# A change to a kernel

A Trainium2 kernel in raw Bass. Each change is traced through the code before it is run; then its result is given, and at the end why.

## The inputs

From the reference program:

~~~python
D_MODEL = 1024
BATCH = 1
SEQ = 1024
DEPTH = 1
DEC_BATCH = 8
DEC_SEQ = 8
PAST_LEN = 4096
PAGE_SIZE = 128
D_MIX = D_MODEL
D_ATTN = D_MIX // 2
D_CONV = D_MIX - D_ATTN
HEAD_DIM = 64
N_HEADS = D_ATTN // HEAD_DIM
N_IDX_HEADS = 8
IDX_DIM = 32
TOPK_MAX = 256
CONV_WIDTH = 3
D_FF = 4 * D_MODEL
N_BUCKETS = 32
MAX_DISTANCE = 128
Q_BLOCK = 128
EPS = 1e-6
ATTN_SCALE = HEAD_DIM ** -0.5
INDEX_SCALE = (IDX_DIM ** -0.5) * (N_IDX_HEADS ** -0.5)
SPLITS = (D_ATTN, D_ATTN, D_ATTN,
          N_IDX_HEADS * IDX_DIM, IDX_DIM,
          N_IDX_HEADS,
          D_CONV, D_CONV, D_CONV)
D_IN = sum(SPLITS)
kernel_name = "hymba_dsa_shortconv_decode_step"
_drawn_inputs = setup_inputs
def setup_inputs(seed: int = 0) -> dict:
    key = jax.random.key(seed)
    ks = jax.random.split(key, 20)
    n_pages = PAST_LEN // PAGE_SIZE
    in_use = DEC_BATCH * n_pages
    n_phys = in_use + max(1, in_use // 4)
    f32 = jnp.float32
    nrm = lambda k, shape, s=1.0: (jax.random.normal(k, shape, f32) * s)
    page_table = jax.random.permutation(ks[0], n_phys)[:in_use].reshape(DEC_BATCH, n_pages).astype(jnp.int32)
    return {
        "x_prompt": nrm(ks[1], (BATCH, SEQ, D_MODEL)),
        "x_sample": nrm(ks[2], (DEC_BATCH, DEC_SEQ, D_MODEL)),
        "cache_k": nrm(ks[3], (DEPTH, n_phys, PAGE_SIZE, N_HEADS, HEAD_DIM)),
        "cache_v": nrm(ks[4], (DEPTH, n_phys, PAGE_SIZE, N_HEADS, HEAD_DIM)),
        "cache_kidx": nrm(ks[5], (DEPTH, n_phys, PAGE_SIZE, IDX_DIM)),
        "state_conv": nrm(ks[6], (DEPTH, DEC_BATCH, CONV_WIDTH - 1, D_CONV)),
        "page_table": page_table,
        "rel_bias": nrm(ks[7], (N_BUCKETS, N_HEADS), 0.5),
        "g_mix": 1.0 + nrm(ks[8], (DEPTH, D_MODEL), 0.01),
        "w_in": nrm(ks[9], (DEPTH, D_MODEL, D_IN), D_MODEL ** -0.5),
        "conv_w": nrm(ks[10], (DEPTH, CONV_WIDTH, D_CONV), CONV_WIDTH ** -0.5),
        "w_out": nrm(ks[11], (DEPTH, D_MIX, D_MODEL), D_MIX ** -0.5),
        "g_mlp": 1.0 + nrm(ks[12], (DEPTH, D_MODEL), 0.01),
        "w_up": nrm(ks[13], (DEPTH, D_MODEL, D_FF), D_MODEL ** -0.5),
        "w_down": nrm(ks[14], (DEPTH, D_FF, D_MODEL), D_FF ** -0.5),
        "g_final": 1.0 + nrm(ks[15], (D_MODEL,), 0.01),
    }
def setup_inputs(seed=0):
    import zlib
    import numpy as np
    out = dict(_drawn_inputs(seed))
    spreads = {}
    factors = {}
    for name, (base, spread) in spreads.items():
        noise = np.random.default_rng([zlib.crc32(name.encode()), seed]).standard_normal(out[name].shape)
        drawn = base * np.exp(spread * noise) if base else spread * noise
        out[name] = __import__('jax').numpy.asarray(drawn.astype(out[name].dtype))
    for name, factor in factors.items():
        out[name] = (out[name] * factor).astype(out[name].dtype)
    return out
~~~

## The kernel

This version passes the check below. Parts that the changes do not touch are left out, as marked.

~~~python
from contextlib import ExitStack
import numpy as np
import concourse.bass as bass
from concourse import mybir
from concourse.alu_op_type import AluOpType as ALU
ACT = mybir.ActivationFunctionType
F32 = mybir.dt.float32
F32R = mybir.dt.float32r
I32 = mybir.dt.int32
BF16 = mybir.dt.bfloat16
U16 = mybir.dt.uint16
U8 = mybir.dt.uint8
AX = mybir.AxisListType.X
ds = bass.ds
P = 128
D = 1024
KT = D // P
SEQ = 1024
NB = SEQ // P
DB, DS = 8, 8
SMP = DB * DS
TOK = SEQ + SMP
PAST, PAGE = 4096, 128
NPG = PAST // PAGE
NPAIR = NPG // 2
H, HD = 8, 64
IH, ID = 8, 32
DA = H * HD
DC = D - DA
FF = 4 * D
TOPK = 256
NBUCK, MAXDIST = 32, 128
EPS = 1e-6
SCALE_Q = HD ** -0.5
SCALE_I = (ID ** -0.5) * (IH ** -0.5)
NEG = -1e30
LOW = -3.4028234663852886e38
TILES = [(t * P, min(P, TOK - t * P)) for t in range((TOK + P - 1) // P)]
NT = len(TILES)
CH = [(0, 384), (384, 384), (768, TOK - 768)]
CW = 384
C_Q, C_K, C_V, C_QI = 0, DA, 2 * DA, 3 * DA
C_KI = C_QI + IH * ID
C_BG = C_KI + ID + IH
C_CG, C_H = C_BG + DC, C_BG + 2 * DC
NIDX = ID + IH
DIN = C_H + DC
FIRST = TOPK // P
SEGW = [(i + 1) * P for i in range(FIRST, NB)]
NEWC = 2 * NPG * P // 4
SEGW.append(NEWC + SMP)
NSEG = len(SEGW)
SEGO = [sum(SEGW[:s]) for s in range(NSEG)]
SMPSEG = NSEG - 1
SCW = sum(SEGW)
TIEBITS = 13
R_GMIX, R_GMLP, R_GFIN, R_CW, R_ST = 0, KT, 2 * KT, 3 * KT, 3 * KT + 3 * (DC // P)
NROWS = R_ST + DB * 2 * (DC // P)
XW, LIMIT = KT * TOK, 52712
SBUF_BASE = 16512
K_ID, K_ONE, K_FREE, K_M01, K_NF, K_CAUS, K_SQ = 0, 128, 256, 384, 448, 512, 768
KW = 784
def build_constants():
# ... lines 64 to 75 left out
    one = np.uint16(0x3F80)
# ... lines 77 to 81 left out
    def bucket(dist):
        n = np.maximum(dist, 0)
        half = NBUCK // 2
        nf = np.maximum(n, 1).astype(np.float32)
        large = half + (np.log(nf / np.float32(half)) / np.float32(math.log(MAXDIST / half))
                        * np.float32(NBUCK - half)).astype(np.int32)
        return np.where(n < half, n, np.minimum(large, NBUCK - 1))
# ... lines 89 to 105 left out
    rank[:64, NEWC:] = PAST + DS - (PAST + np.arange(SMP) % DS)[None, :]
    sel = np.zeros((P, DB, P), np.float32)
    for b in range(DB):
        sel[r, b, (r // 64) * 64 + b * 8 + r % 8] = 1.0
    ints = np.zeros((P, 64), np.int32)
    ints[:, :31] = 1 << (30 - np.arange(31))
    return {"c_main": c, "c_ohp": ohp, "c_ohs": ohs.reshape(NBUCK, -1), "c_rank": rank.astype(np.uint16),
            "c_sel": sel.reshape(P, -1), "c_seld": seld.reshape(P, -1), "c_bd": own_head.astype(np.uint16), "c_ints": ints,
            "c_tie": np.broadcast_to(2.0 ** (TIEBITS - 1 - np.arange(16, dtype=np.float32)), (P, 16)).copy()}
UNITS = []
for t in range(NT + 1):
    if t < NT:
        UNITS.append(("idx", t, "dve"))
    if t:
        UNITS.append(("kit", t - 1, "dve"))
# ... lines 121 to 134 left out
NFIRST = next(u for u, x in enumerate(UNITS) if x[0] == "v")
UPOS = {(k, x): u for u, (k, x, _) in enumerate(UNITS)}
UCNT = []
# ... lines 138 to 141 left out
NPB = 6
LAST_OF_SLAB = {2: ("k", NT - 1), 3: ("q", (3, 2)), 4: ("bg", (0, 2)), 5: ("bg", (1, 2))}
VLAG = 10
LGN = NB * H
NSTEP = LGN + VLAG + 1
NTILE = DB * NPAIR
STEP_MAX = {H * (b + 1): b for b in range(DB)}
STEP_SUM = {H * (b + 1) + 2: b for b in range(DB)}
STEP_OUT = {H * (b + 1) + VLAG: b for b in range(DB)}
# ... lines 151 to 154 left out
STEP_MASK = {H * (s + FIRST - 1) + 1 + part: (s, part) for s in range(NB - FIRST) for part in range(5)}
STEP_ROW = {H * (i + 1) + 1: i for i in range(NB)}
STEP_TURN = {H * (i + 1) + 2: i for i in range(NB)}
def build(nc, a, outs):
    ctx = ExitStack()
    with ctx:
        def sem(name):
            return ctx.enter_context(nc.semaphore(name))
        def at(name, lo, n, dtype=F32):
            return nc.alloc_sbuf_tensor_at(name, [P, n], dtype, offset=SBUF_BASE + 4 * lo).ap()
        x_region = at("x_region", 0, XW)
        arena = at("arena", XW, LIMIT - XW)
        params = at("params", LIMIT, NROWS + CW)
        def span(lo, hi):
            assert hi <= XW or XW <= lo
            return x_region[:, lo:hi] if hi <= XW else arena[:, lo - XW:hi - XW]
        psum = ctx.enter_context(nc.psum_tensor("psum", [P, 8, 512], F32))
        btab = nc.dram_tensor("bias_scratch", [H, P, 383], F32).ap()
        wscr = nc.dram_tensor("wi_scratch", [SMP, IH], F32).ap()
        top = [0]
        def place(n, at=None):
            if at is None:
                at = top[0]
                top[0] += n
            return span(at, at + n), at
        def v3(ap, **k):
            return ap.rearrange("p (a b) -> p a b", **k)
        xT_, XAT = place(KT * TOK)
# ... lines 183 to 187 left out
        const, _ = place(KW)
# ... lines 189 to 191 left out
        ints_, _ = place(64)
        ints = ints_.bitcast(I32)
        tieb, _ = place(16)
        sq_, SQAT = place(2 * CW)
        sq = v3(sq_, a=2)
        kiw_, _ = place(NT * NIDX)
        kiw = v3(kiw_, a=NT)
        wis_, _ = place(NT * IH)
        wis = v3(wis_, a=NT)
        bS_, _ = place(192)
        rbd, _ = place(8)
        rb31, _ = place(8)
        cnt2, _ = place(8)
        pgidx_, _ = place(2)
        pgidx = pgidx_.bitcast(I32)
        small, _ = place(64)
# ... lines 208 to 213 left out
        ptb_, _ = place(DB * NPG)
        ptb = ptb_.bitcast(I32)
# ... lines 216 to 218 left out
        dst_, _ = place(32)
        rs8_, _ = place(16)
        rs8 = v3(rs8_, a=2)
        rinv8, _ = place(8)
        ulast_, _ = place(4 * 18)
# ... lines 224 to 226 left out
        V_, VAT = place(NT * DA)
        V = v3(V_, a=NT)
        QIAT = top[0]
# ... lines 230 to 233 left out
        slab, _ = place(2 * KT * 512)
        slab = slab.rearrange("p (s k c) -> p s k c", s=2, k=KT)
        uw = 2 + SEQ + DB * (2 + DS)
        ubuf, _ = place(uw)
        usm = ubuf[:, 2 + SEQ:uw].rearrange("p (b t) -> p b t", b=DB)
        top[0] = W0 + 10240
        HR = (top[0] + 7) // 8 * 8 - 8 - 2 * CW
# ... lines 241 to 243 left out
        ohp, _ = place(383, VAT + 1024)
        btsb, _ = place(383, VAT + 1408)
        ohs, _ = place(3072, KTAT)
        RQ_, _ = place(512, KTAT + 3072)
        RQ = RQ_.rearrange("p (q h r) -> p q h r", q=DS, h=H)
        kx, _ = place(4096, MIXAT)
        kiTc_, _ = place(4096, MIXAT + 4096)
        kiTc = v3(kiTc_, a=32)
        QiBD_, _ = place(2048, KTAT)
        QiBD = QiBD_.rearrange("p (b k h q) -> p b k h q", b=DB, k=4, h=IH)
        WB_, _ = place(1024, KTAT + 2048)
        WB = v3(WB_, a=DB)
        SEL_, _ = place(1024, KTAT + 3072)
        SEL = v3(SEL_, a=DB)
        wcol, _ = place(8, KTAT + 4096)
        def up8(x):
            return (x + 7) // 8 * 8
# ... lines 261 to 266 left out
        qdec_, _ = place(1024, MIXAT + 6656)
# ... lines 268 to 270 left out
        urow_, _ = place(512, KRAT)
        SC, SCAT = place(SCW, XAT)
# ... lines 273 to 276 left out
        RANK = span(QIAT, QIAT + 1056).bitcast(U16)
        TZ = span(QIAT + 1056, QIAT + 2112).bitcast(U16)
        cum = span(NTAT + 8192, NTAT + 8704).bitcast(U16)
        TM = span(QIAT, QIAT + 1056).bitcast(BF16)
        QB_, _ = place(2048, QIAT + 1056)
        QB = QB_.rearrange("p (b a c) -> p b a c", b=DB, a=4)
        pr_, _ = place(2048, W0)
        prob = v3(pr_, a=2)
        pT_, _ = place(2048, W0 + 2048)
        probT = pT_.rearrange("p (s k q) -> p s k q", s=2, k=NB)
        mnear_, _ = place(2048, W0 + 4096)
        mnear = mnear_.rearrange("p (h c) -> p h c", h=H)
        nbias_, _ = place(2048, W0 + 6144)
        nbias = nbias_.rearrange("p (h c) -> p h c", h=H)
        arow, _ = place(512, KRAT)
        rings = [place(4096, NTAT + 4096 * k)[0].rearrange("p (s k d) -> p s k d", s=4, k=2) for k in range(2)]
        kring, vring = rings
        KTb_, _ = place(2048, W0 + 8192)
        KTb = KTb_.rearrange("p (s a k) -> p s a k", s=4, a=4)
        LW = NPAIR * P + SMP
        L_, LAT = place(2 * LW, XAT + SEGO[SMPSEG])
        L = v3(L_, a=2)
# ... lines 299 to 303 left out
        PTd_, _ = place(2 * 384, SQAT)
        PTd = v3(PTd_, a=2)
        od, _ = place(DA // 2, NTAT + 8192)
# ... lines 307 to 310 left out
        def split(name, n, hi_at, lo_at, a):
            hi = at(name + "_hi", hi_at, n, F32R)
            lo = at(name + "_lo", lo_at, n, F32R)
            full = at(name + "_full", lo_at, n)
            return v3(hi, a=a), v3(lo, a=a), v3(full, a=a)
        HW_ = 4 * CW
        hrelu = v3(at("hrelu", HR, 2 * CW), a=2)
        MB = (KTAT + 7) // 8 * 8
# ... lines 319 to 324 left out
        def bank(b):
            return psum[:, b, :]
        const_in, rows_in, ptab_in, pgidx_in = sem("const_in"), sem("rows_in"), sem("ptab_in"), sem("pgidx_in")
# ... lines 328 to 330 left out
        norm_ready, pj_ready, pj_act, pj_dve = sem("norm_ready"), sem("pj_ready"), sem("pj_act"), sem("pj_dve")
# ... lines 332 to 338 left out
        si_sum, sc_out, rank_in, sel_done = sem("si_sum"), sem("sc_out"), sem("rank_in"), sem("sel_done")
        rbd_ready, bt_ready = sem("rbd_ready"), sem("bt_ready")
        bt_sb, bt_out, nbias_in, bs_ready = sem("bt_sb"), sem("bt_out"), sem("nbias_in"), sem("bs_ready")
        bs_done, mnear_ready, lg_ready, lg_max = sem("bs_done"), sem("mnear_ready"), sem("lg_ready"), sem("lg_max")
# ... lines 343 to 346 left out
        qb_ready, k_used, v_used, kt_ready = sem("qb_ready"), sem("k_used"), sem("v_used"), sem("kt_ready")
        kt_act, kt_dve, folded, l_done = sem("kt_act"), sem("kt_dve"), sem("folded"), sem("l_done")
        exp_done = sem("exp_done")
        wout_in, x2_turned, x2_dve, x2_act = sem("wout_in"), sem("x2_turned"), sem("x2_dve"), sem("x2_act")
        wup_in, wdn_in, wo_ready, wo_done = sem("wup_in"), sem("wdn_in"), sem("wo_ready"), sem("wo_done")
        up_ready, h_ready, dn_ready, y_done = sem("up_ready"), sem("h_ready"), sem("dn_ready"), sem("y_done")
        wup_hi, wup_lo, wdn_hi, wdn_lo, h_act = sem("wup_hi"), sem("wup_lo"), sem("wdn_hi"), sem("wdn_lo"), sem("h_act")
        pool_turns, qb_zero = sem("pool_turns"), sem("qb_zero")
        y_turned, up_relu, yr_act, yr_dve = sem("y_turned"), sem("up_relu"), sem("yr_act"), sem("yr_dve")
        x_in = [sem(f"x_in{t}") for t in range(NT)]
        x2_in = [sem(f"x2_in{t}") for t in range(NT)]
        slab_in = [sem(f"slab_in{n}") for n in range(8)]
        kring_in = [sem(f"kring_in{s}") for s in range(4)]
        vring_in = [sem(f"vring_in{s}") for s in range(4)]
# ... lines 361 to 371 left out
        def rows_of(big, smp, t):
            o, w = TILES[t]
            return big[o:o + w, :] if t < NB else smp
        kp = outs[2].rearrange("l b s h d -> (l b s) (h d)")
        vp = outs[3].rearrange("l b s h d -> (l b s) (h d)")
        kip = outs[4].rearrange("l b s d -> (l b s) d")
        cp = outs[5].rearrange("l b s d -> (l b s) d")
        ks = outs[6].rearrange("l b s h d -> (l b s) (h d)")
        vs = outs[7].rearrange("l b s h d -> (l b s) (h d)")
        kis = outs[8].rearrange("l b s d -> (l b s) d")
        cs = outs[9].rearrange("l b s d -> (l b s) d")
        ck = a["cache_k"].rearrange("l n (r k) h d -> (l n) r (k h d)", k=2)
        cv = a["cache_v"].rearrange("l n (r k) h d -> (l n) r (k h d)", k=2)
        cki = a["cache_kidx"].rearrange("l n r d -> (l n) (r d)")
        NIX = (NB - FIRST + 1) * IH
        ptc, tot = [], 0
        for n in range(LGN):
            ptc.append(tot)
            tot += 1 if n // H < 4 else 2
# ... lines 391 to 393 left out
        def stat_bank(r, c):
            return c if r == 0 else 6 + c % 2
        GROUP = [(kind, c, j) for kind, c in (("up", 0), ("up", 1), ("down", 0), ("up", 2), ("down", 1), ("down", 2))
                 for j in range(4 if kind == "up" else KT)]
        GCNT = [sum(x[0] == kind for x in GROUP[:u]) for u, (kind, _, _) in enumerate(GROUP)]
        @block.sync
        def _(sp):
# ... lines 401 to 403 left out
            for r0, src in ((R_GMIX, a["g_mix"].rearrange("l (r c) -> (l r) c", c=P)),
# ... lines 405 to 407 left out
                            (R_ST, a["state_conv"].rearrange("l b s (r c) -> (l b s r) c", c=P))):
                sp.dma_start(krow_[r0:r0 + src.shape[0], 0:P], src).then_inc(rows_in, 16)
            for t in range(2, NT):
                sp.dma_start(xrow[t][0:TILES[t][1], :], rows_of(xp, xs, t)).then_inc(x_in[t], 16)
            sp.dma_start(ptb, a["page_table"].rearrange("b g -> (b g)").rearrange("(o n) -> o n", o=1)
                         .broadcast_to([P, DB * NPG])).then_inc(ptab_in, 16)
            sp.dma_start(pgidx, a["page_table"].rearrange("b g -> (b g)").rearrange("(c p) -> p c", p=P), allow_slow_non_contiguous=True).then_inc(pgidx_in, 16)
            sp.dma_start(rbd[0:NBUCK, :], a["rel_bias"]).then_inc(rb_in, 16)
            sp.dma_start(rb31[0:NBUCK, :], a["rel_bias"][NBUCK - 1:NBUCK, :].broadcast_to([NBUCK, H])).then_inc(rb_in, 16)
            sp.dma_start(ohp[0:NBUCK, :], a["c_ohp"]).then_inc(ohp_in, 16)
            sp.dma_start(ohs[0:NBUCK, :], a["c_ohs"]).then_inc(ohs_in, 16)
            sp.dma_start(ints, a["c_ints"]).then_inc(ptab_in, 16)
            sp.dma_start(tieb, a["c_tie"]).then_inc(ptab_in, 16)
            def load_slab(n):
                if n == 0:
                    sp.dma_start(slab[:, 0, :, 0:IH * ID + NIDX], w_in_v[:, :, C_QI:C_QI + IH * ID + NIDX]).then_inc(slab_in[0], 16)
                elif n < 4:
                    c0 = (C_V, C_K, C_Q)[n - 1]
                    sp.dma_start(slab[:, n % 2, :, :], w_in_v[:, :, c0:c0 + 512]).then_inc(slab_in[n], 16)
                else:
                    for g, c0 in enumerate((C_CG, C_H, C_BG)):
                        c0 += (n - 4) * P
                        sp.dma_start(slab[:, n % 2, :, g * P:(g + 1) * P], w_in_v[:, :, c0:c0 + P]).then_inc(slab_in[n], 16)
            load_slab(0)
            load_slab(1)
            sp.wait_ge(bt_sb, 1)
            sp.dma_start(btab, btsb[0:H, :].rearrange("h (o c) -> h o c", o=1).broadcast_to([H, P, 383])).then_inc(bt_out, 16)
            sp.wait_ge(wi_ready, 1)
            sp.dma_start(wscr, wis[0:SMP, NT - 1, :]).then_inc(wi_out, 16)
# ... lines 437 to 439 left out
            for k in range(2):
                for h in range(IH):
                    sp.dma_start(wcol[k * 64 + h * 8:k * 64 + h * 8 + 8, :],
                                 wscr[:, h].rearrange("(b q) -> q b", b=DB), allow_slow_non_contiguous=True).then_inc(wi_in, 16)
            sp.wait_ge(pj_ready, NFIRST)
            load_slab(2)
            sp.wait_ge(pj_ready, UPOS[("v", NT - 1)] + 1)
            load_slab(3)
            sp.wait_ge(si_sum, 32)
            sp.dma_start(RANK, a["c_rank"]).then_inc(rank_in, 16)
            for n in range(4, 8):
                sp.wait_ge(pj_ready, UPOS[LAST_OF_SLAB[n - 2]] + 1)
                load_slab(n)
            sp.dma_start(own_head_u, a["c_bd"]).then_inc(seld_in, 16)
            sp.wait_ge(kst[1], 16 * 4)
            sp.dma_start(seld_u, a["c_seld"]).then_inc(seld_in, 16)
            sp.wait_ge(pj_ready, len(UNITS))
            sp.wait_ge(bt_out, 16)
            sp.dma_start(nbias, bass.AP(btab.tensor, P - 1, [[382, P], [383 * P, H], [1, 2 * P]])).then_inc(nbias_in, 16)
            sp.wait_ge(ptab_in, 48)
            def pages(i, src, ring, ring_in, used):
                _, ids = nc.values_load_multi_w_load_instructions(
                    ptb[0:1, ds(i * 8, 8)], engines=[mybir.EngineType.SP], min_val=0, max_val=src.shape[0] - 1,
                    skip_runtime_bounds_check_because="the page table holds indices of physical pages")
                for s in range(4):
                    sp.wait_ge(used, i * 4 + s + 1)
                    for g in range(2):
                        sp.dma_start(ring[64 * g:64 * g + 64, s, :, :],
                                     src[ds(ids[2 * s + g], 1), :, :].rearrange("o r (k d) -> (o r) k d", k=2)).then_inc(ring_in[s], 16)
            with sp.Fori(0, VLAG // 2) as i:
                pages(i, ck, kring, kring_in, k_used)
            with sp.Fori(VLAG // 2, LGN // 2) as i:
                pages(i, ck, kring, kring_in, k_used)
                pages(i - VLAG // 2, cv, vring, vring_in, v_used)
            with sp.Fori(LGN // 2, LGN // 2 + 2) as i:
                pages(i - VLAG // 2, cv, vring, vring_in, v_used)
            sp.wait_ge(pv_done, LGN)
            sp.wait_ge(kt_used, NTILE)
            for t in range(NT):
                sp.dma_start(xrow2[t][0:TILES[t][1], :], rows_of(xp, xs, t)).then_inc(x2_in[t], 16)
            with sp.Fori(LGN // 2 + 2, NSTEP // 2) as i:
                pages(i - VLAG // 2, cv, vring, vring_in, v_used)
            sp.dma_start(wout, w_out_v).then_inc(wout_in, 16)
            sp.wait_ge(x2_turned, 2 * NT)
            sp.dma_start(wu_full, w_up_v[:, :, 0:512]).then_inc(wup_in, 16)
            sp.wait_ge(wo_ready, 3 * KT)
            sp.dma_start(wd_full, w_dn_v[:, 0:4, :]).then_inc(wdn_in, 16)
            with sp.Fori(1, 8) as g:
                sp.wait_ge(up_ready, g * 12)
                sp.dma_start(wu_full, w_up_v[:, :, ds(g * 512, 512)]).then_inc(wup_in, 16)
                sp.wait_ge(dn_ready, g * 24)
                sp.dma_start(wd_full, w_dn_v[:, ds(g * 4, 4), :]).then_inc(wdn_in, 16)
            for t in range(NT):
                sp.wait_ge(yr_act, t + 1)
# ... lines 494 to 498 left out
        def _(pool):
            def store_k(t):
                pool.wait_ge(pj_act, UCNT[UPOS[("k", t)]])
                pool.dma_start(rows_of(kp, ks, t), krow[0:TILES[t][1], t % 2, :]).then_inc(kst[t % 2], 16)
            pool.wait_ge(pgidx_in, 16)
            pool.wait_ge(x_turned, 2 * NT)
            pool.indirect_dma_start(kx, None, cki, bass.IndirectOffsetOnAxis(ap=pgidx[:, 0:1], axis=0)).then_inc(kx_in, 16)
            pool.wait_ge(idx_act, NT)
            for t in range(NT):
# ... lines 508 to 513 left out
            pool.wait_ge(kx_turned, 8)
            pool.indirect_dma_start(kx, None, cki, bass.IndirectOffsetOnAxis(ap=pgidx[:, 1:2], axis=0)).then_inc(kx_in, 16)
            for t in range(NT):
                pool.wait_ge(pj_act, UCNT[UPOS[("v", t)]])
                pool.dma_start(rows_of(vp, vs, t), V[0:TILES[t][1], t, :]).then_inc(vst, 16)
            for t in range(NT):
                store_k(t)
            pool.wait_ge(sel_done, 1)
            pool.memset(QB_, 0.0).then_inc(qb_zero, 1)
            pool.wait_ge(urow_ready, 1)
            pool.dma_start(cp, urow_[0:2, :]).then_inc(ust, 16)
            pool.dma_start(cs, urow_[2:18, :]).then_inc(ust, 16)
            pool.wait_ge(nbias_in, 16)
            for i in range(NB):
                c0 = P if i == 0 else 0
                if i >= FIRST:
                    pool.wait_ge(sel_done, i - FIRST + 2)
                m = (const[:, K_CAUS + c0:K_CAUS + 2 * P] if i < FIRST
                     else seg[i - FIRST][:, (i - 1) * P:(i + 1) * P])
                for h in range(H):
                    if i:
                        pool.wait_ge(lg_max, H * (i - 1) + h + 1)
                    pool.tensor_tensor(mnear[:, h, c0:2 * P], nbias[:, h, c0:2 * P], m, ALU.add).then_inc(mnear_ready, 1)
            with pool.Fori(0, 8) as g:
                pool.wait_ge(wup_hi, g + 1)
                pool.sem_inc(pool_turns, 1)
                pool.tensor_tensor(wu_lo, wu_full, wu_hi, ALU.subtract).then_inc(wup_lo, 1)
                pool.wait_ge(wdn_in, g * 16 + 16)
                pool.sem_inc(pool_turns, 1)
# ... lines 543 to 552 left out
        def _(act):
            def rms(r, c):
                o, w = CH[c]
                for k in range(KT):
                    n = 24 * r + 8 * c + k
                    if n >= 2:
                        act.wait_ge(sq_used, n - 1)
                    act.activation(sq[:, n % 2, 0:w], xT[:, k, o:o + w], ACT.Square).then_inc(sq_ready, 1)
                act.wait_ge(sq_used, 24 * r + 8 * c + 8)
                if 3 * r + c >= 1:
                    act.wait_ge(norm_ready, 3 * r + c)
                act.activation(root[:, 0:w], psum[:, stat_bank(r, c), 0:w], ACT.Sqrt, bias=eps, scale=1.0 / D).then_inc(root_ready, 1)
# ... lines 565 to 573 left out
            def unit(u):
                kind, x, e = UNITS[u]
                b = bank(u % NPB)
                if kind == "idx":
                    act.wait_ge(pj_ready, u + 1)
                    w = TILES[x][1]
                    ins = act.activation(kiw[0:w, x, :], b[0:w, IH * ID:IH * ID + NIDX], ACT.Copy)
                    if x >= FIRST:
                        if x >= FIRST + 2:
                            act.wait_ge(pj_ready, UPOS[("qt", (x - 2, 1))] + 1)
                        q = b[0:w, 0:IH * ID].rearrange("p (h o d) -> p h o d", h=IH, o=1)
                        ins = act.activation(qrep[0:w, x % 2, :, 0:2, :], q.broadcast_to([w, IH, 2, ID]), ACT.Copy)
# ... lines 586 to 589 left out
                if e != "act":
                    return
                act.wait_ge(pj_ready, u + 1)
                if kind == "qt":
                    t, g = x
# ... lines 595 to 649 left out
            def kt_evac(m):
                act.wait_ge(kt_ready, m + 1)
                if m >= 2:
                    act.wait_ge(kt_used, m - 1)
                act.activation(KTb[:, (2 * m) % 4, :, :], bank(4).rearrange("p (a b) -> p a b", a=4), ACT.Copy).then_inc(kt_act, 1)
# ... lines 655 to 689 left out
            def up_weights(g):
                act.wait_ge(wup_in, g * 16 + 16)
                act.activation(wu_hi, wu_full, ACT.Copy).then_inc(wup_hi, 1)
# ... lines 693 to 729 left out
        def _(pe):
            def rms(r, c):
                o, w = CH[c]
                if r and c == 2:
                    pe.wait_ge(root_ready, 3 * r + 1)
                for k in range(KT):
                    n = 24 * r + 8 * c + k
                    pe.wait_ge(sq_ready, n + 1)
                    pe.matmul(psum[:, stat_bank(r, c), 0:w], ones, sq[:, n % 2, 0:w], start=(k == 0), stop=(k == KT - 1)).then_inc(sq_used, 1)
# ... lines 739 to 768 left out
            def unit(u):
# ... lines 770 to 810 left out
                else:
# ... lines 812 to 821 left out
                    for k in range(KT):
                        i = pe.matmul(b[:, 0:w], slab[:, s, k, col:col + P], nT[:, k, o:o + w], start=(k == 0), stop=(k == KT - 1))
                i.then_inc(pj_ready, 1)
            for u in range(NFIRST):
                unit(u)
# ... lines 827 to 841 left out
            for half in range(2):
                pe.wait_ge(kx_in, 16 * (half + 1))
                for g in range(8):
                    q = 8 * half + g
# ... lines 846 to 850 left out
                    i.then_inc(kx_turned, 1)
                pe.wait_ge(kc_act, 4 * (half + 1))
                pe.wait_ge(kc_dve, 4 * (half + 1))
                def sums(n):
                    pe.wait_ge(si_relu, n + 1)
                    pe.matmul(bank(n % 4), WB[:, n // 4, :], relu[:, n % 2, :], start=(n < 4), stop=(n >= 28),
                              skip_group_check=True).then_inc(si_sum, 1)
# ... lines 858 to 875 left out
            pe.wait_ge(urow_ready, 1)
            pe.wait_ge(sel_done, 1)
            pe.wait_ge(seld_in, 32)
            pe.wait_ge(qb_ready, 1)
            bank6, bank2 = [None], [None]
            def k_turn(m):
                s = m % 4
                pe.wait_ge(kring_in[s], 32 * (m // 4 + 1))
                for kk in range(2):
                    if m:
                        pe.wait_ge((kt_act, kt_dve)[kk], m)
                    for k in range(4):
                        i = pe.transpose(bank(4 + kk)[:, k * P:(k + 1) * P], kring[:, s, kk, k * P:(k + 1) * P], ident)
                    i.then_inc((kt_ready, k_used)[kk], 1)
            def k_masks(n):
                b, c0 = n // H, 2 * n % NPAIR * P
                bias = n % H == H - 1
                pe.matmul(bank(6)[:, 0:2 * P], seld[:, b, :], TM[:, c0:c0 + 2 * P], start=True, stop=False, skip_group_check=True)
                if bias:
                    pe.matmul(bank(6)[:, P:2 * P], ident, bS_[:, 0:P], start=False, stop=False, skip_group_check=True)
            def k_logits(n, tt):
                m = 2 * n + tt
                b, c = n // H, tt * P
                pe.wait_ge(kt_act, m + 1)
                pe.wait_ge(kt_dve, m + 1)
                for k2 in range(2):
                    for g in range(4):
                        kk, hh = divmod(g, 2)
                        k = 2 * hh + k2
                        i = pe.matmul(bank(6)[32 * g:32 * g + 32, c:c + P], QB[:, b, k, 32 * hh:32 * hh + 32],
                                      KTb[:, (2 * m + kk) % 4, k, :], start=False, stop=(k2 == 1), skip_group_check=True)
                i.then_inc(kt_used, 1)
            def new_logits(b):
                o = bank(6)[:, 256:256 + SMP]
                pe.matmul(o, seld[:, b, :], TM[:, NEWC:NEWC + SMP], start=True, stop=False, skip_group_check=True)
                pe.matmul(o[0:64, :], ident[0:64, 0:64], bS_[0:64, P:P + SMP], start=False, stop=False, skip_group_check=True)
                for k in range(4):
                    pe.matmul(o[0:64, :], QB[:, b, k, :], kT[:, k, SEQ:TOK], start=False, stop=(k == 3), skip_group_check=True)
            def fold(b):
                pe.wait_ge(od_ready, b + 1)
                for k in range(4):
                    hh, c = divmod(k, 2)
                    i = pe.matmul(bank(6)[:, 320 + 8 * k:328 + 8 * k], od[:, c * P:(c + 1) * P],
                                  const[:, K_SQ + hh * DS:K_SQ + (hh + 1) * DS], start=True, stop=True)
                return i
            def p_turn(n):
                j = n - VLAG
                b, t = j // H, 2 * (j % H)
                pe.wait_ge(exp_done, b + 1)
                if bank2[0]:
                    pe.wait_ge(*bank2[0])
                for k in range(2):
                    i = pe.transpose(bank(2)[:, k * P:(k + 1) * P], L[:, b % 2, (t + k) * P:(t + k + 1) * P], ident)
                if t == 0:
                    i = pe.transpose(bank(2)[0:SMP, 256:384], L[:, b % 2, NPAIR * P:LW], ident)
                i.then_inc(pd_ready, 1)
                bank2[0] = (pd_done, j + 1)
            def vals(n, tt):
# ... lines 934 to 937 left out
                if m % NPAIR == 0:
                    if b:
                        pe.wait_ge(od_ready, b)
                    for g in range(4):
                        pe.matmul(bank(7)[32 * g:32 * g + 32, 0:256], PTd[0:SMP, n % 2, 256 + 32 * g:288 + 32 * g],
                                  V[0:SMP, NT - 1, 256 * (g % 2):256 * (g % 2) + 256], start=True, stop=False)
                pe.wait_ge(vring_in[s], 32 * (m // 4 + 1))
                for g in range(4):
                    kk, hh = divmod(g, 2)
                    i = pe.matmul(bank(7)[32 * g:32 * g + 32, 0:256], PTd[:, n % 2, tt * P + 32 * g:tt * P + 32 * g + 32],
                                  vring[:, s, kk, 256 * hh:256 * hh + 256],
                                  start=False, stop=(m % NPAIR == NPAIR - 1))
                i.then_inc(v_used, 1)
            def logits(n):
                i_, h = divmod(n, H)
                w = (i_ + 1) * P
                if n:
                    pe.wait_ge(lg_max, n)
                r0 = 64 * (h % 2)
                for c in range(0, w, 512):
                    cw = min(512, w - c)
                    i = pe.matmul(psum[:, c // 512, 0:cw], mixT[r0:r0 + 64, h // 2, i_ * P:(i_ + 1) * P],
                                  kT[r0:r0 + 64, h // 2, c:c + cw], start=True, stop=True)
                i.then_inc(lg_ready, 1)
            def turn(n, g):
                i_ = n // H
                if 4 * g > i_:
                    return
                pe.wait_ge(p_ready, n + 1)
                if bank2[0]:
                    pe.wait_ge(*bank2[0])
                for k in range(4 * g, min(4 * g + 4, i_ + 1)):
                    i = pe.transpose(bank(2)[:, (k - 4 * g) * P:(k - 4 * g + 1) * P], prob[:, n % 2, k * P:(k + 1) * P], ident)
                i.then_inc(pt_ready, 1)
                bank2[0] = (pt_dve, pcount[n + 1]) if g else (pt_act, n + 1)
            def values(n):
                i_, h = divmod(n, H)
                pe.wait_ge(pt_act, n + 1)
                if i_ >= 4:
                    pe.wait_ge(pt_dve, pcount[n + 1])
                if h == 0 and i_:
                    pe.wait_ge(arow_ready, i_)
                for k in range(i_ + 1):
                    i = pe.matmul(bank(3)[:, h * HD:(h + 1) * HD], probT[:, n % 2, k, :], V[:, k, h * HD:(h + 1) * HD],
                                  start=(k == 0), stop=(k == i_))
                i.then_inc(pv_done, 1)
            for n in range(NSTEP):
# ... lines 985 to 990 left out
                if n < LGN:
                    if n % H == 0:
                        pe.wait_ge(mnear_ready, 1)
                    logits(n)
                if VLAG <= n < LGN + VLAG:
# ... lines 996 to 1111 left out
        def _(dve):
            steps = [0, 0]
            def link(ins):
                ins.then_inc(dve_step, 1)
                steps[1] += 1
                dve.wait_ge(dve_step, steps[0] + steps[1])
            def rms(r, c):
                o, w = CH[c]
                dve.wait_ge(root_ready, 3 * r + c + 1)
                link(dve.reciprocal(root[:, 0:w], root[:, 0:w]))
                for k in range(KT):
                    i = dve.scalar_tensor_tensor(out=(n_full if r == 1 else nT)[:, k, o:o + w], in0=xT[:, k, o:o + w], scalar=colsT[:, r * KT + k:r * KT + k + 1],
                                                 in1=root[:, 0:w], op0=ALU.mult, op1=ALU.mult)
                if r == 1:
                    link(i)
                    link(dve.tensor_copy(n_hi[:, :, o:o + w], n_full[:, :, o:o + w]))
                    i = dve.tensor_tensor(n_lo[:, :, o:o + w], n_full[:, :, o:o + w], n_hi[:, :, o:o + w], ALU.subtract)
                i.then_inc(norm_ready, 1)
# ... lines 1130 to 1206 left out
            def conv_in(ch):
                for c in range(3):
                    unit(UPOS[("h", (ch, c))])
            def conv_out(ch):
                for c in range(3):
                    unit(UPOS[("bg", (ch, c))])
# ... lines 1213 to 1236 left out
            for n in range(NIX):
# ... lines 1238 to 1243 left out
                if h == 0:
                    dve.tensor_scalar(dst, v, wis[0:r, blk, h:h + 1], None, ALU.mult).then_inc(ix_acc, 1)
                else:
                    dve.wait_ge(ix_acc, n)
                    dve.scalar_tensor_tensor(out=dst, in0=v, scalar=wis[0:r, blk, h:h + 1], in1=dst, op0=ALU.mult, op1=ALU.add).then_inc(ix_acc, 1)
            dve.wait_ge(ix_acc, NIX)
            new = seg[SMPSEG][0:SMP, NEWC:NEWC + SMP]
# ... lines 1251 to 1253 left out
            dve.wait_ge(sel_in, 16)
            dve.tensor_tensor(WB, SEL, wcol.rearrange("p (b o) -> p b o", o=1).broadcast_to([P, DB, P]), ALU.mult).then_inc(wb_ready, 1)
            for half in range(2):
                for g in range(1, 8, 2):
                    if half:
                        dve.wait_ge(si_ready, 16)
                    dve.wait_ge(kx_turned, 8 * half + g + 1)
                    dve.tensor_copy(kiTc[:, 4 * g:4 * g + 4, :], bank(7).rearrange("p (a b) -> p a b", a=4)).then_inc(kc_dve, 1)
            dve.wait_ge(si_sum, 32)
# ... lines 1263 to 1265 left out
            dve.wait_ge(sc_out, 1)
            dve.wait_ge(causal_done, NB - FIRST)
            candi, thri, gei = cand.bitcast(I32), thr.bitcast(I32), ge.bitcast(I32)
            link(dve.memset(cand, 0.0))
            dc, dn = cnt[:, SMPSEG:NSEG], SMPSEG
            def both_halves():
                dve.tensor_copy(cnt2[0:64, 0:1], cnt[64:128, SMPSEG:NSEG])
                link(dve.tensor_copy(cnt2[64:128, 0:1], cnt[0:64, SMPSEG:NSEG]))
                link(dve.tensor_tensor(dc, dc, cnt2[:, 0:1], ALU.add))
            def count(op, cmp_):
                for s in [SMPSEG] + list(range(SMPSEG)):
                    i = dve.tensor_scalar(junk[:, SEGO[s]:SEGO[s] + SEGW[s]], seg[s], cmp_[:, s:s + 1], None, op, op1=ALU.add, accum_out=cnt[:, s:s + 1])
                link(i)
                both_halves()
            count(ALU.is_ge, cand)
            link(dve.tensor_scalar(thri, cnt, float(TOPK), -1.0, ALU.is_ge, ALU.add))
            def loop(lo, hi, per, body):
                if hi - lo < 8:
                    for it in range(lo, hi):
                        body(it)
                    return
                assert (hi - lo) % 2 == 0
                base = steps[1]
                with dve.Fori(0, (hi - lo) // 2) as it:
                    for k in range(2):
                        steps[0], steps[1] = it * (2 * per), base + k * per
                        body(it * 2 + (lo + k))
                        assert steps[1] == base + (k + 1) * per, (steps, base)
                steps[0], steps[1] = 0, base + (hi - lo) * per
            def bit(it):
                link(dve.tensor_tensor(candi, thri, ints[:, ds(it, 1)].broadcast_to([P, NSEG]), ALU.bitwise_xor))
                count(ALU.is_ge, cand)
                link(dve.scalar_tensor_tensor(out=gei, in0=cnt, scalar=float(TOPK), in1=ints[:, ds(it, 1)].broadcast_to([P, NSEG]),
                                              op0=ALU.is_ge, op1=ALU.mult))
                link(dve.tensor_tensor(thri, thri, gei, ALU.bitwise_xor))
            dve.wait_ge(ptab_in, 48)
            loop(0, 22, 6, bit)
            loop(22, 24, 6, bit)
            conv_in(0)
            loop(24, 25, 6, bit)
            conv_out(0)
            loop(25, 28, 6, bit)
            conv_in(1)
# ... lines 1309 to 1319 left out
            def tie_bit(it):
                link(dve.tensor_tensor(tc, tv, tieb[:, ds(it, 1)], ALU.add))
                link(dve.tensor_scalar(junk[:, 0:SEGW[SMPSEG]], TZ, tc, None, ALU.is_ge, op1=ALU.add, accum_out=dc))
                both_halves()
                link(dve.tensor_tensor(gm, dc, need[:, SMPSEG:NSEG], ALU.is_ge))
                link(dve.tensor_tensor(gm, gm, tieb[:, ds(it, 1)], ALU.mult))
                link(dve.tensor_tensor(tv, tv, gm, ALU.add))
# ... lines 1327 to 1336 left out
            dve.memset(TM[64:128, NEWC:NEWC + SMP], NEG)
            dve.tensor_scalar(TM[0:64, NEWC:NEWC + SMP], smp[0:64, NEWC:NEWC + SMP], -1.0, -NEG, ALU.add, ALU.mult).then_inc(sel_done, 1)
            conv_out(3)
            dve.wait_ge(ulast_turned, 1)
            dve.wait_ge(kst[0], 16 * 5)
            dve.wait_ge(kst[1], 16 * 4)
            dve.tensor_copy(urow_[0:18, :], bank(6)[0:18, :]).then_inc(urow_ready, 1)
            dve.wait_ge(qb_zero, 1)
            for e in range(2):
                for k in range(4):
# ... lines 1347 to 1350 left out
            def prompt_mask(s, part):
# ... lines 1352 to 1362 left out
                else:
                    dve.tensor_scalar(seg[s], seg[s], NEG, None, ALU.mult).then_inc(sel_done, 1)
            def logit_max(n):
                i_, h = divmod(n, H)
                w = (i_ + 1) * P
                dve.wait_ge(lg_ready, n + 1)
                if n:
                    dve.wait_ge(lg_max, n)
                if h == 0:
                    dve.wait_ge(mnear_ready, H * i_ + H)
                    if i_ >= FIRST:
                        dve.wait_ge(sel_done, i_ - FIRST + 2)
                if n >= 2:
                    dve.wait_ge(pt_ready, ptc[n - 1])
                if n >= 4:
                    dve.wait_ge(p_ready, n - 3)
                v = psum[:, 0:2, :].rearrange("p a b -> p (a b)")
                far = max(0, w - 2 * P)
                c0 = 2 * P - (w - far)
                pr = prob[:, n % 2, :]
                if far:
                    m = seg[i_ - FIRST][:, 0:far]
                    dve.tensor_tensor_reduce(pr[:, 0:far], v[:, 0:far], m, 1.0, LOW, ALU.add, ALU.max, mm[:, 0:1]).then_inc(dve_step, 1)
                    steps[1] += 1
                    link(dve.tensor_tensor_reduce(pr[:, far:w], v[:, far:w], mnear[:, h, c0:2 * P], 1.0, LOW, ALU.add, ALU.max, mm[:, 1:2]))
                    dve.tensor_reduce(nmx[:, n % 4:n % 4 + 1], mm, AX, ALU.max, negate=True).then_inc(lg_max, 1)
                else:
                    link(dve.tensor_tensor_reduce(pr[:, far:w], v[:, far:w], mnear[:, h, c0:2 * P], 1.0, LOW, ALU.add, ALU.max, mm[:, 1:2]))
                    dve.tensor_scalar(nmx[:, n % 4:n % 4 + 1], mm[:, 1:2], -1.0, None, ALU.mult).then_inc(lg_max, 1)
            def turn(n):
                i_, h = divmod(n, H)
                if i_ < 4:
                    return
                dve.wait_ge(pt_ready, ptc[n] + 2)
                dve.wait_ge(pv_done, n - 1)
                dve.tensor_copy(probT[:, n % 2, 4:i_ + 1, :], bank(2).rearrange("p (a b) -> p a b", a=4)[:, 0:i_ - 3, :]).then_inc(pt_dve, 1)
            def block_row(i_):
                dve.wait_ge(p_ready, H * (i_ + 1))
                link(dve.reciprocal(rinv8, rs8[:, i_ % 2, :]))
                dve.wait_ge(pv_done, H * (i_ + 1))
                if i_:
                    dve.wait_ge(arow_turned, i_)
                else:
                    dve.wait_ge(ust, 32)
                dve.tensor_tensor(arow.rearrange("p (h d) -> p h d", h=H), bank(3).rearrange("p (h d) -> p h d", h=H),
                                  rinv8.rearrange("p (h o) -> p h o", o=1).broadcast_to([P, H, HD]), ALU.mult).then_inc(arow_ready, 1)
            def block_cols(i_):
                dve.wait_ge(arow_turned, i_ + 1)
                dve.tensor_copy(mixT[:, 0:4, i_ * P:(i_ + 1) * P], bank(2).rearrange("p (a b) -> p a b", a=4)).then_inc(blk_done, 1)
            def kt_evac(m):
                dve.wait_ge(k_used, m + 5)
                if m >= 2:
                    dve.wait_ge(kt_used, m - 1)
                dve.tensor_copy(KTb[:, (2 * m + 1) % 4, :, :], bank(5).rearrange("p (a b) -> p a b", a=4)).then_inc(kt_dve, 1)
            def swap_halves(src):
                dve.tensor_copy(dsw[0:64, :], src[64:128, :])
                link(dve.tensor_copy(dsw[64:128, :], src[0:64, :]))
# ... lines 1420 to 1437 left out
            for n in range(NSTEP):
                if n in STEP_OUT:
                    b = STEP_OUT[n]
                    dve.wait_ge(v_used, NPAIR * (b + 1) + 4)
                    dve.scalar_tensor_tensor(out=od, in0=bank(7)[:, 0:256], scalar=drs[:, b % 2:b % 2 + 1],
                                             in1=own_head, op0=ALU.mult, op1=ALU.mult).then_inc(od_ready, 1)
# ... lines 1444 to 1512 left out
NAMES = ["x_prompt", "x_sample", "cache_k", "cache_v", "cache_kidx", "state_conv", "page_table", "rel_bias",
         "g_mix", "w_in", "conv_w", "w_out", "g_mlp", "w_up", "w_down", "g_final"]
OUTS = [(1, SEQ, D), (DB, DS, D), (1, 1, SEQ, H, HD), (1, 1, SEQ, H, HD), (1, 1, SEQ, ID), (1, 1, 2, DC),
        (1, DB, DS, H, HD), (1, DB, DS, H, HD), (1, DB, DS, ID), (1, DB, 2, DC)]
def kernel(**inputs):
# ... lines 1518 to 1523 left out
    for n, v in given.items():
        arrays[f"in_{n}"] = v
        aps[n] = nc.dram_tensor(f"in_{n}", v.shape, mybir.dt.from_np(v.dtype), kind="ExternalInput").ap()
    outs = [nc.dram_tensor(f"out_{i}", s, F32, kind="ExternalOutput").ap() for i, s in enumerate(OUTS)]
# ... lines 1528 to 1531 left out
~~~

## The check

Each version is built for the chip and then run in the instruction-level simulator with its race detector on. The run must end, and the outputs must be finite and agree with the reference within bounds. A version can fail by a data race, a semaphore race, a deadlock, NaN or inf, wrong values, a read of memory that it has not written, or a refusal by the build. The simulator fills memory that was never written with NaN and refuses most reads of bytes that still belong to an earlier tile.

## Change 1, to the kernel above

~~~diff
--- before.py
+++ after.py
@@ -109,6 +109,7 @@
         sel[r, b, (r // 64) * 64 + b * 8 + r % 8] = 1.0
     ints = np.zeros((P, 64), np.int32)
     ints[:, :31] = 1 << (30 - np.arange(31))
+    ints[:, 32] = r % 64
     return {"c_main": c, "c_ohp": ohp, "c_ohs": ohs.reshape(NBUCK, -1), "c_rank": rank.astype(np.uint16),
             "c_sel": sel.reshape(P, -1), "c_seld": seld.reshape(P, -1), "c_bd": own_head.astype(np.uint16), "c_ints": ints,
             "c_tie": np.broadcast_to(2.0 ** (TIEBITS - 1 - np.arange(16, dtype=np.float32)), (P, 16)).copy()}
@@ -351,7 +352,7 @@
         wup_in, wdn_in, wo_ready, wo_done = sem("wup_in"), sem("wdn_in"), sem("wo_ready"), sem("wo_done")
         up_ready, h_ready, dn_ready, y_done = sem("up_ready"), sem("h_ready"), sem("dn_ready"), sem("y_done")
         wup_hi, wup_lo, wdn_hi, wdn_lo, h_act = sem("wup_hi"), sem("wup_lo"), sem("wdn_hi"), sem("wdn_lo"), sem("h_act")
-        pool_turns, qb_zero = sem("pool_turns"), sem("qb_zero")
+        pool_turns, qb_zero, rows_of_pages = sem("pool_turns"), sem("qb_zero"), sem("rows_of_pages")
         y_turned, up_relu, yr_act, yr_dve = sem("y_turned"), sem("up_relu"), sem("yr_act"), sem("yr_dve")
         x_in = [sem(f"x_in{t}") for t in range(NT)]
         x2_in = [sem(f"x2_in{t}") for t in range(NT)]
@@ -380,8 +381,8 @@
         vs = outs[7].rearrange("l b s h d -> (l b s) (h d)")
         kis = outs[8].rearrange("l b s d -> (l b s) d")
         cs = outs[9].rearrange("l b s d -> (l b s) d")
-        ck = a["cache_k"].rearrange("l n (r k) h d -> (l n) r (k h d)", k=2)
-        cv = a["cache_v"].rearrange("l n (r k) h d -> (l n) r (k h d)", k=2)
+        ck = a["cache_k"].rearrange("l n (r k) h d -> (l n r) (k h d)", k=2)
+        cv = a["cache_v"].rearrange("l n (r k) h d -> (l n r) (k h d)", k=2)
         cki = a["cache_kidx"].rearrange("l n r d -> (l n) (r d)")
         NIX = (NB - FIRST + 1) * IH
         ptc, tot = [], 0
@@ -456,29 +457,10 @@
             sp.wait_ge(pj_ready, len(UNITS))
             sp.wait_ge(bt_out, 16)
             sp.dma_start(nbias, bass.AP(btab.tensor, P - 1, [[382, P], [383 * P, H], [1, 2 * P]])).then_inc(nbias_in, 16)
-            sp.wait_ge(ptab_in, 48)
-            def pages(i, src, ring, ring_in, used):
-                _, ids = nc.values_load_multi_w_load_instructions(
-                    ptb[0:1, ds(i * 8, 8)], engines=[mybir.EngineType.SP], min_val=0, max_val=src.shape[0] - 1,
-                    skip_runtime_bounds_check_because="the page table holds indices of physical pages")
-                for s in range(4):
-                    sp.wait_ge(used, i * 4 + s + 1)
-                    for g in range(2):
-                        sp.dma_start(ring[64 * g:64 * g + 64, s, :, :],
-                                     src[ds(ids[2 * s + g], 1), :, :].rearrange("o r (k d) -> (o r) k d", k=2)).then_inc(ring_in[s], 16)
-            with sp.Fori(0, VLAG // 2) as i:
-                pages(i, ck, kring, kring_in, k_used)
-            with sp.Fori(VLAG // 2, LGN // 2) as i:
-                pages(i, ck, kring, kring_in, k_used)
-                pages(i - VLAG // 2, cv, vring, vring_in, v_used)
-            with sp.Fori(LGN // 2, LGN // 2 + 2) as i:
-                pages(i - VLAG // 2, cv, vring, vring_in, v_used)
             sp.wait_ge(pv_done, LGN)
             sp.wait_ge(kt_used, NTILE)
             for t in range(NT):
                 sp.dma_start(xrow2[t][0:TILES[t][1], :], rows_of(xp, xs, t)).then_inc(x2_in[t], 16)
-            with sp.Fori(LGN // 2 + 2, NSTEP // 2) as i:
-                pages(i - VLAG // 2, cv, vring, vring_in, v_used)
             sp.dma_start(wout, w_out_v).then_inc(wout_in, 16)
             sp.wait_ge(x2_turned, 2 * NT)
             sp.dma_start(wu_full, w_up_v[:, :, 0:512]).then_inc(wup_in, 16)
@@ -523,17 +505,34 @@
             pool.wait_ge(urow_ready, 1)
             pool.dma_start(cp, urow_[0:2, :]).then_inc(ust, 16)
             pool.dma_start(cs, urow_[2:18, :]).then_inc(ust, 16)
-            pool.wait_ge(nbias_in, 16)
-            for i in range(NB):
+            def page_pair(m, src, ring, ring_in, used):
+                pool.wait_ge(used, m + 1)
+                pool.indirect_dma_start(ring[:, m % 4].rearrange("p k d -> p (k d)"), None, src,
+                                        bass.IndirectOffsetOnAxis(ap=ptb[:, 2 * m:2 * m + 1], axis=0)).then_inc(ring_in[m % 4], 16)
+            def near_mask(i, h):
                 c0 = P if i == 0 else 0
-                if i >= FIRST:
-                    pool.wait_ge(sel_done, i - FIRST + 2)
                 m = (const[:, K_CAUS + c0:K_CAUS + 2 * P] if i < FIRST
                      else seg[i - FIRST][:, (i - 1) * P:(i + 1) * P])
-                for h in range(H):
-                    if i:
-                        pool.wait_ge(lg_max, H * (i - 1) + h + 1)
-                    pool.tensor_tensor(mnear[:, h, c0:2 * P], nbias[:, h, c0:2 * P], m, ALU.add).then_inc(mnear_ready, 1)
+                if i >= FIRST and h == 0:
+                    pool.wait_ge(sel_done, i - FIRST + 2)
+                if i:
+                    pool.wait_ge(lg_max, H * (i - 1) + h + 1)
+                pool.tensor_tensor(mnear[:, h, c0:2 * P], nbias[:, h, c0:2 * P], m, ALU.add).then_inc(mnear_ready, 1)
+            pool.wait_ge(pj_ready, len(UNITS))
+            pool.wait_ge(rows_of_pages, 1)
+            for m in range(4):
+                page_pair(m, ck, kring, kring_in, k_used)
+            pool.wait_ge(nbias_in, 16)
+            for h in range(H):
+                near_mask(0, h)
+            for n in range(-2, LGN + VLAG - 2):
+                for m in (2 * n + 4, 2 * n + 5):
+                    if 4 <= m < NTILE:
+                        page_pair(m, ck, kring, kring_in, k_used)
+                    if m >= 2 * VLAG:
+                        page_pair(m - 2 * VLAG, cv, vring, vring_in, v_used)
+                if 0 <= n < LGN - H:
+                    near_mask(n // H + 1, n % H)
             with pool.Fori(0, 8) as g:
                 pool.wait_ge(wup_hi, g + 1)
                 pool.sem_inc(pool_turns, 1)
@@ -880,7 +879,7 @@
             bank6, bank2 = [None], [None]
             def k_turn(m):
                 s = m % 4
-                pe.wait_ge(kring_in[s], 32 * (m // 4 + 1))
+                pe.wait_ge(kring_in[s], 16 * (m // 4 + 1))
                 for kk in range(2):
                     if m:
                         pe.wait_ge((kt_act, kt_dve)[kk], m)
@@ -941,7 +940,7 @@
                     for g in range(4):
                         pe.matmul(bank(7)[32 * g:32 * g + 32, 0:256], PTd[0:SMP, n % 2, 256 + 32 * g:288 + 32 * g],
                                   V[0:SMP, NT - 1, 256 * (g % 2):256 * (g % 2) + 256], start=True, stop=False)
-                pe.wait_ge(vring_in[s], 32 * (m // 4 + 1))
+                pe.wait_ge(vring_in[s], 16 * (m // 4 + 1))
                 for g in range(4):
                     kk, hh = divmod(g, 2)
                     i = pe.matmul(bank(7)[32 * g:32 * g + 32, 0:256], PTd[:, n % 2, tt * P + 32 * g:tt * P + 32 * g + 32],
@@ -1299,6 +1298,12 @@
                                               op0=ALU.is_ge, op1=ALU.mult))
                 link(dve.tensor_tensor(thri, thri, gei, ALU.bitwise_xor))
             dve.wait_ge(ptab_in, 48)
+            pages = ptb.rearrange("p (t g) -> p t g", g=2)
+            for g in range(2):
+                half = slice(64 * g, 64 * g + 64)
+                i = dve.tensor_scalar(pages[half, :, 0], pages[half, :, g], 64.0, None, ALU.mult)
+            link(i)
+            dve.tensor_tensor(pages[:, :, 0], pages[:, :, 0], ints[:, 32:33].broadcast_to([P, NTILE]), ALU.add).then_inc(rows_of_pages, 1)
             loop(0, 22, 6, bit)
             loop(22, 24, 6, bit)
             conv_in(0)
@@ -1368,10 +1373,9 @@
                 dve.wait_ge(lg_ready, n + 1)
                 if n:
                     dve.wait_ge(lg_max, n)
-                if h == 0:
-                    dve.wait_ge(mnear_ready, H * i_ + H)
-                    if i_ >= FIRST:
-                        dve.wait_ge(sel_done, i_ - FIRST + 2)
+                dve.wait_ge(mnear_ready, n + 1)
+                if h == 0 and i_ >= FIRST:
+                    dve.wait_ge(sel_done, i_ - FIRST + 2)
                 if n >= 2:
                     dve.wait_ge(pt_ready, ptc[n - 1])
                 if n >= 4:
~~~

### Trace

1. Hunks, in order.
- `ints[:, 32] = r % 64`: column 32 of `c_ints`.
- New semaphore `rows_of_pages`.
- `ck` and `cv` flatten to rows of 1024 floats, indexed by page * 64 + r.
- SP loses `wait_ge(ptab_in, 48)`, the function `pages` and four `Fori` loops, with their waits on `k_used` and `v_used`.
- Pool gains `page_pair` (indirect DMA, one per tile, +16) and `near_mask`. It waits on `pj_ready` and `rows_of_pages`, loads four K tiles and builds masks for block 0. Then a loop mixes K loads, V loads and masks.
- PE waits on `kring_in` and `vring_in` in 16s instead of 32s.
- DVE rewrites the even columns of `ptb` as row indices and increments `rows_of_pages`.
- `logit_max` waits `mnear_ready >= n + 1` on every trip.

2. Are the row indices right? `pages` is `ptb` viewed as [128, 128, 2]. For g=0, partitions 0-63 of column 2m become page[2m] * 64. For g=1, partitions 64-127 of column 2m become page[2m+1] * 64. Adding r % 64 gives the row. The old code put page 2m+g at `ring[64 * g:64 * g + 64, s]` with row r, and m = 4i + s, so the mapping agrees. There are 320 physical pages, so the largest index is 319 * 64 + 63 = 20479, below 2^24 and exact in the fp32 ALU. All inputs are in place: `ptb`, `ints` and `tieb` bring `ptab_in` to 48, and the wait for 48 stands just above. Column 32 lies inside the 64 columns of `ints`, and `bit` reads only columns 0-30.

3. Is the unlinked first `tensor_scalar` ordered with the add? It writes partitions 0-63; the second writes 64-127 and is linked. VectorE is strict FIFO, and the second completion follows the first through the same pipe. The g=1 write also does not touch the bytes of g=0. `steps[1]` grows by one before `loop` takes `base = steps[1]`, so the later counts still agree.

4. Do the ring counts agree? Each tile is now one DMA with +16 on `kring_in[m % 4]`. PE waits 16 * (m // 4 + 1): tile 0 takes 16, tile 4 takes 32, tile 127 takes 512. A slot's next load waits `used >= m + 1`, the old threshold i*4+s+1. `kt_evac` waits `k_used >= m + 5` and `STEP_OUT` waits NPAIR*(b+1)+4, so both counters start from 4. The lines that give those 4 are left out, but the thresholds have not moved. One load per slot is in flight at a time.

5. Is the indirect DMA legal? Its out is [128, 1024] in SBUF, its index a [P, 1] int32 slice and its source a DRAM tensor of 1024-wide rows. That is the form of the `kx` gather, and the Trainium skill's DMA page assigns indirect DMAs to GPSIMD. A gather may have any row indices inside its source.

6. What did SP's removed waits order? Before the `xrow2` loads SP also passed `v_used` up to 28*4+4 = 116, and before `wout` up to 128. Now only `pv_done >= 64` and `kt_used >= 128` stand there. Whether `xrow2` or `wout` shares bytes with something read late, such as `V[0:SMP, NT - 1]`, cannot be settled, because their placement is left out. This stays open and is not used.

7. Can Pool's single queue stall? The engine sequencer takes Pool's instructions in order, so a mask wait now also holds back the page loads behind it. First trips:
- Before the loop: K tiles 0-3, masks 0-7 of block 0.
- n=-2, -1: m is 0-3, nothing happens.
- n=0: K tiles 4, 5 need `k_used` 5, 6, that is turns of tiles 0 and 1. Then `near_mask(1, 0)` waits `lg_max >= 1`.
- n=7: K tiles 18, 19, then `near_mask(1, 7)` waits `lg_max >= 8`.
These follow the progress of PE and DVE without a cycle.

8. Trip n=8: m = 20, 21. K tiles 20 and 21 are issued, and since m >= 2*VLAG = 20, V tiles 0 and 1 too. Then `near_mask(2, 0)` runs, with i = 2 = FIRST and h = 0, so it does `pool.wait_ge(sel_done, 2)`.

9. Who makes `sel_done` 2? The first increment comes before the step loop, at the TM write. The second is the last branch of `prompt_mask(s, part)`, the `else` with `seg[s] * NEG ... then_inc(sel_done, 1)`. `STEP_MASK` puts s=0 at H*(0+2-1)+1+part = 9 + part, with part 0 to 4. The bodies of the other branches are left out, but `else` follows them over five parts, so it is part 4, step 13.

10. Can DVE and PE reach step 13 while Pool waits in trip 8? Loaded so far: K tiles 0-21, V tiles 0-1. `k_logits(n, tt)` uses m = 2n + tt, two tiles a step: n=11 needs tiles 22 and 23. `k_turn(22)` waits `kring_in[2] >= 96`. Slot 2 has received tiles 2, 6, 10, 14, 18, hence 80. Tile 22 belongs to Pool trip n=9, behind the blocked wait. PE stops there. Likewise V: `p_turn(n)` starts at n=10 with j=0, and the second pair of V tiles, 2 and 3, also comes only in trip 9.

11. Could unseen ordering inside the step loop avoid it? Suppose K turns run a step late: tile 22 is then due at step 12, still before 13. `STEP_MAX` places the maximum of sequence 0 at step 8, right after its tiles 0-15, so the K lag is at most about one step. If turns run ahead, the stop comes sooner. DVE cannot run on alone: `kt_evac` for the odd bank waits `k_used >= m + 5`, and `logit_max(12)` or `logit_max(13)` waits on `lg_ready` from the blocked PE. So neither reaches step 13.

12. Was this wait harmless before? The old Pool waited the same `sel_done` for block 2, but SP issued the pages on another sequencer. PE went on and DVE reached step 13. The block 2 masks were needed only at step 16. The change moves their wait to trip 8, five steps before the producer, while the loads lead by about two steps.

13. The circle: Pool waits `sel_done` 2 from DVE step 13; DVE waits for PE's turns and logits; PE waits on `kring_in[2]` (or `vring_in[2]`) for tiles that Pool has yet to issue. No timing breaks it. The open question of step 6 concerns work after `pv_done` 64, which is never reached. The forecast is a deadlock in the attention loop, around steps 10-12.

Verdict before the run: it deadlocks (chance of passing: 5 in 100).

### Result

The version was refused by the build.

~~~text
AssertionError: integer add on dt.int32: both inputs are broadcast or strided along the free dim; the exact integer add streams one of them contiguously — copy one to a contiguous tile first
  line 1532, in kernel: build(nc, aps, outs)
  line 1110, in build: @block.vector
  line 1306, in _: dve.tensor_tensor(pages[:, :, 0], pages[:, :, 0], ints[:, 32:33].broadcast_to([P, NTILE]), ALU.add).then_inc(rows_of_pages, 1)
~~~

## Trying a fix

The build refuses the final row-index add. `pages[:, :, 0]` takes every second `ptb` column, a stride of 2, and `ints[:, 32:33].broadcast_to([P, NTILE])` has stride 0, so neither int32 input is contiguous. Both views came with the change. The repair needs the same sum without that add: page * 64 has six zero low bits and r % 64 fits them, so XOR equals addition. `bit` already XORs int32 with a broadcast `ints` column.

Steps 8 to 13 give a second fault, mended too: trip 8 waits for `sel_done` 2 from step 13, ahead of tile 22's load. A mask must follow its producer's loads yet precede its use. Moving masks five trips later puts `near_mask(2, 0)` in trip 13, with K tiles through 31 issued, before step 16.

~~~diff
--- before.py
+++ after.py
@@ -532,6 +532,6 @@
                     if m >= 2 * VLAG:
                         page_pair(m - 2 * VLAG, cv, vring, vring_in, v_used)
-                if 0 <= n < LGN - H:
-                    near_mask(n // H + 1, n % H)
+                if 5 <= n < LGN - H + 5:
+                    near_mask((n - 5) // H + 1, (n - 5) % H)
             with pool.Fori(0, 8) as g:
                 pool.wait_ge(wup_hi, g + 1)
@@ -1304,5 +1304,5 @@
                 i = dve.tensor_scalar(pages[half, :, 0], pages[half, :, g], 64.0, None, ALU.mult)
             link(i)
-            dve.tensor_tensor(pages[:, :, 0], pages[:, :, 0], ints[:, 32:33].broadcast_to([P, NTILE]), ALU.add).then_inc(rows_of_pages, 1)
+            dve.tensor_tensor(pages[:, :, 0], pages[:, :, 0], ints[:, 32:33].broadcast_to([P, NTILE]), ALU.bitwise_xor).then_inc(rows_of_pages, 1)
             loop(0, 22, 6, bit)
             loop(22, 24, 6, bit)
~~~

XOR leaves every row index unchanged and avoids the refused integer add. All 56 later masks still run, in trips 5 to 60 of a loop ending at 71; mask 16 comes in trip 13, after the loads that step 13 needs. Two risks remain: the left-out PE order may make a V wait hold back a K load, and the SP waits removed may have protected `xrow2` or `wout`. A pass is more likely than not. Chance of passing: 66 in 100.

The patched version passed the check.

The run confirms that the patched version builds and passes; it was not run on a chip. XOR cures the refused add for the check, with the same row indices. The later masks are not proven to cure a stall, since no run tested that hunk alone; each now stands in the trip numbered three below the step of its use, where change 1 had eight. Copying one add input to a contiguous tile would be another repair.

## Why change 1 failed

The deciding rule comes from the message: an exact int32 add must stream one input contiguously. Before the change no row index had to be computed, since SP loaded the page numbers and addressed whole pages.

The Trainium skill's page on VectorE scalar operands says that XOR is exact on the 32-bit lane, so the replacement needs no fp32 arithmetic.

For the masks, a wait on one queue must not stand ahead of work that its producer needs.

On a chip. The build refuses this version, so no program exists and nothing reaches a chip.

The trace in hindsight. The forecast of a deadlock was not what the build reported. Step 2 visited the failing add but checked only values: range, fp32 exactness and who filled `ptb` and `ints`. Its fp32 premise does not describe this add, which the message names the exact integer add. Step 3 checked its ordering. Neither wrote down the operand steps, although `g=2` in the rearrange and the broadcast of one column print them as two and zero. Step 5 tested legality for the indirect DMA alone.

The deadlock of steps 7 to 13 was never run. Its counts hold on recount, but its producer's step and the order of PE's turns rest on left-out lines. The patched version does not have this order, because its masks come five trips later. Its pass fits the finding without proving it. The open question of step 6, on SP's removed waits, brought no failure in the patched version.

To carry over. When a change adds an int32 `tensor_tensor` add on VectorE, write down the free-dimension step of each input: a strided view plus a broadcast column leaves none contiguous, which this builder refuses. Do this before tracing semaphores, since a refusal comes before any stall.
